# A change to a kernel

A Trainium2 kernel in raw Bass. Each change is traced through the code before it is run; then its result is given, and at the end why.

## The inputs

From the reference program:

~~~python
D_MODEL = 1024
BATCH = 1
SEQ = 1024
DEPTH = 1
DEC_BATCH = 8
DEC_SEQ = 1
PAST_LEN = 8192
PAGE_SIZE = 128
N_MEM = 256
D_MIX = D_MODEL
D_CONV = D_MIX // 2
D_GLA = D_MIX - D_CONV
CONV_W = 31
GLA_HEADS = 4
GLA_DK = D_GLA // 2 // GLA_HEADS
GLA_DV = D_GLA // GLA_HEADS
GLA_RANK = 16
GLA_TAU = 16.0
GLA_CHUNK = 16
XA_HEADS = 4
XA_HD = D_MODEL // XA_HEADS
D_FF = 4 * D_MODEL
EPS = 1e-6
D_IN = 2 * D_CONV + 2 * GLA_HEADS * GLA_DK + GLA_HEADS * GLA_DV + D_GLA + GLA_RANK
kernel_name = 'hybrid_conformer_gla_xattn_decoder_step'
_drawn_inputs = setup_inputs
def setup_inputs(seed: int = 0) -> dict:
    key = jax.random.key(seed)
    ks = jax.random.split(key, 32)
    f32 = jnp.float32
    def nrm(k, shape, scale):
        return scale * jax.random.normal(k, shape, f32)
    return {
        'x_prompt': nrm(ks[0], (BATCH, SEQ, D_MODEL), 1.0),
        'x_sample': nrm(ks[1], (DEC_BATCH, DEC_SEQ, D_MODEL), 1.0),
        'cache_conv': nrm(ks[2], (DEPTH, DEC_BATCH, CONV_W - 1, D_CONV), 0.5),
        'state_gla': nrm(ks[3], (DEPTH, DEC_BATCH, GLA_HEADS, GLA_DK, GLA_DV), 1.0),
        'cache_mem_k': nrm(ks[4], (DEPTH, DEC_BATCH, N_MEM, XA_HEADS, XA_HD), 1.0),
        'cache_mem_v': nrm(ks[5], (DEPTH, DEC_BATCH, N_MEM, XA_HEADS, XA_HD), 1.0),
        'mem_prompt': nrm(ks[6], (BATCH, N_MEM, D_MODEL), 1.0),
        'norm_mix_g': 1.0 + nrm(ks[7], (DEPTH, D_MODEL), 0.02),
        'w_in': nrm(ks[8], (DEPTH, D_MODEL, D_IN), D_MODEL ** -0.5),
        'w_alpha': nrm(ks[9], (DEPTH, GLA_RANK, GLA_HEADS * GLA_DK), GLA_RANK ** -0.5),
        'b_alpha': nrm(ks[10], (DEPTH, GLA_HEADS * GLA_DK), 0.1),
        'w_dw': nrm(ks[11], (DEPTH, CONV_W, D_CONV), CONV_W ** -0.5),
        'b_dw': nrm(ks[12], (DEPTH, D_CONV), 0.02),
        'conv_ln_g': 1.0 + nrm(ks[13], (DEPTH, D_CONV), 0.02),
        'conv_ln_b': nrm(ks[14], (DEPTH, D_CONV), 0.02),
        'gla_norm_g': 1.0 + nrm(ks[15], (DEPTH, GLA_DV), 0.02),
        'w_out': nrm(ks[16], (DEPTH, D_MIX, D_MODEL), D_MIX ** -0.5),
        'norm_xa_g': 1.0 + nrm(ks[17], (DEPTH, D_MODEL), 0.02),
        'mem_norm_g': 1.0 + nrm(ks[18], (DEPTH, D_MODEL), 0.02),
        'w_xq': nrm(ks[19], (DEPTH, D_MODEL, D_MODEL), D_MODEL ** -0.5),
        'w_xk': nrm(ks[20], (DEPTH, D_MODEL, D_MODEL), D_MODEL ** -0.5),
        'w_xv': nrm(ks[21], (DEPTH, D_MODEL, D_MODEL), D_MODEL ** -0.5),
        'w_xo': nrm(ks[22], (DEPTH, D_MODEL, D_MODEL), D_MODEL ** -0.5),
        'norm_ffn_g': 1.0 + nrm(ks[23], (DEPTH, D_MODEL), 0.02),
        'w_up': nrm(ks[24], (DEPTH, D_MODEL, D_FF), D_MODEL ** -0.5),
        'w_down': nrm(ks[25], (DEPTH, D_FF, D_MODEL), D_FF ** -0.5),
        'final_g': 1.0 + nrm(ks[26], (D_MODEL,), 0.02),
    }
def setup_inputs(seed=0):
    import zlib
    import numpy as np
    out = dict(_drawn_inputs(seed))
    spreads = {}
    factors = {'b_dw': 3.599,
     'conv_ln_g': 5.849,
     'conv_ln_b': 7.665,
     'gla_norm_g': 6.857,
     'norm_xa_g': 8.0,
     'mem_norm_g': 2.897,
     'norm_ffn_g': 3.363,
     'final_g': 2.745}
    for name, (base, spread) in spreads.items():
        noise = np.random.default_rng([zlib.crc32(name.encode()), seed]).standard_normal(out[name].shape)
        drawn = base * np.exp(spread * noise) if base else spread * noise
        out[name] = __import__('jax').numpy.asarray(drawn.astype(out[name].dtype))
    for name, factor in factors.items():
        out[name] = (out[name] * factor).astype(out[name].dtype)
    return out
~~~

## The kernel

This version passes the check below. Parts that the changes do not touch are left out, as marked.

~~~python
from contextlib import ExitStack
import concourse.bass as bass
from concourse import mybir
F32 = mybir.dt.float32
F32R = mybir.dt.float32r
I8 = mybir.dt.int8
ALU = mybir.AluOpType
ACT = mybir.ActivationFunctionType
AX = mybir.AxisListType.X
P = 128
D = 1024
KT = D // P
SEQ = 1024
NS = 8
T = NS + SEQ
NB = 3
CB = T // NB
MEM = 256
EPS = 1e-6
DC = 512
CT = DC // P
CW = 31
H = 4
DK = 64
DV = 128
RANK = 16
TAU = 16.0
C = 128
NC_ = SEQ // C
HD = 256
FG = 4
T_KV = 0
T_IN = 16
N_IN = 21
I_A, I_K, I_Q, I_V, I_R = 8, 9, 11, 13, 17
T_OUT = T_IN + N_IN
# ... lines 37 to 41 left out
N_TAPS = CT * CW
ORDER = [("kv", n) for n in range(4)]
for _i in range(12):
    ORDER += [("in", _i), ("kv", 4 + _i)]
ORDER += [("in", _i) for _i in range(12, N_IN)]
# ... lines 47 to 61 stand in the diff
MISC = {name: n for n, name in enumerate(name for p in sorted(AFTER) for name in AFTER[p])}
TAPS_DVE = [(m, w) for m in (0, 2, 3) for w in range(CW)]
TAPS_POOL = [(1, w) for w in range(CW)]
def taps_after(p):
    def upto(q):
        first, last = PLACE["in", 1] + 1, PLACE["in", 12]
# ... lines 68 to 74 left out
P_BDW, P_LNG, P_LNB, P_GLAG, P_BAL = 40, 44, 48, 52, 53
P_WDW = 55
NPAR = P_WDW + CT * CW
def build(nc, a, o):
    names = ExitStack()
    with names:
        base = (nc.sbuf_base + 31) // 32 * 32
        def at(name, offset, shape, dt=F32):
            return nc.alloc_sbuf_tensor_at(name, shape, dt, offset=base + offset)
        def sem(name):
            return names.enter_context(nc.semaphore(name))
        SPLIT = KT * 2 * T * 4
        a_op = at("a_op", 0, [P, KT, 2, T], F32R)
        o1 = SPLIT
        w_split = at("w_split", o1, [P, 2, 2, KT, P], F32R)
        o1 += 2 * 2 * KT * P * 4
        w_raw = at("w_raw", o1, [P, 2, KT, P])
# ... lines 92 to 98 left out
        tmp = at("tmp", o1, [P, 2, T])
# ... lines 100 to 102 left out
        ones = at("ones", o1 + 512, [P, P])
        par = at("par", o1 + 1024, [P, NPAR])
# ... lines 105 to 107 left out
        walpha = at("walpha", o2, [RANK, 2 * P])
        o2 += 1024
        small = at("small", o2, [P, 192])
# ... lines 111 to 118 left out
        o_q = o_y + CT * T * 4
# ... lines 120 to 125 left out
        conv_smp = at("conv_smp", o_cs, [P, CT, NS, CW])
        conv_y = at("conv_y", o_y, [P, CT, T])
        q_t = at("q_t", o_q, [P, 2, T])
        k_t = at("k_t", o_k, [P, 2, T])
        la = at("la", o_z, [P, 2, T])
        v_tok = at("v_tok", o_v, [P, NC_, DC])
        r_t = at("r_t", o_r, [P, H, T])
# ... lines 133 to 135 left out
        x_in = at("x_in", o_y, [P, KT, T])
# ... lines 137 to 141 left out
        msq = at("msq", o_z, [P, KT, MEM])
        sc_t = at("sc_t", o_u, [P, 2, NC_, 2, C])
# ... lines 144 to 150 stand in the diff
        kv = at("kv", ox, [P, 2, 2, 4, MEM], F32R)
        pt = at("pt", ox + 16384, [P, 2, 2, 512], F32R)
        ex = at("ex", ox + 24576, [P, NC_, MEM])
        qzs = at("qzs", o1, [P, KT, 320])
        pz = at("pz", o1 + KT * 320 * 4, [P, 2, H, 80])
        o_cache = o1 + KT * 320 * 4 + 2560
        NCS = 6
# ... lines 158 to 160 left out
        PS = [names.enter_context(nc.psum_tensor(f"ps{i}", [P, NB, 512], F32)) for i in range(2)]
        M = [names.enter_context(nc.psum_tensor(f"m{i}", [P, 512], F32)) for i in range(2)]
        x_part = [sem(f"x_part{i}") for i in range(4)]
# ... lines 164 to 167 left out
        conv_st, conv_lo, gla_lo = sem("conv_st"), sem("conv_lo"), sem("gla_lo")
        zero_s, qzero = sem("zero_s"), sem("qzero")
        goo_s = sem("goo_s")
        vsp, vb_in, smp_s = sem("vsp"), sem("vb_in"), sem("smp_s")
        kx_s2, xr = sem("kx_s2"), [sem("xr0"), sem("xr1")]
        par_in, x_in_s, wa_in, cs_in, st_in = (sem(n) for n in ("par_in", "x_in_s", "wa_in", "cs_in", "st_in"))
        consts, eps_s = sem("consts"), sem("eps_s")
        w_in = [sem("w_in0"), sem("w_in1")]
        w_hi, w_lo = sem("w_hi"), sem("w_lo")
        tile_done = sem("tile_done")
        ps_free = sem("ps_free")
        op_hi, op_lo = sem("op_hi"), sem("op_lo")
# ... lines 180 to 186 left out
        sig_s, u_s, silu_s = sem("sig_s"), sem("u_s"), sem("silu_s")
# ... lines 188 to 190 left out
        yn_s = sem("yn_s")
        lsub_s, lexp_s, lev_s, pp_s, sel_s = (sem(n) for n in ("lsub_s", "lexp_s", "lev_s", "pp_s", "sel_s"))
        qk_in_s, kx_s, qi_s, kt_s, ktr_s, kvp_s, dec_s, st_s, go_s, gor_s = (sem(n) for n in (
            "qk_in_s", "kx_s", "qi_s", "kt_s", "ktr_s", "kvp_s", "dec_s", "st_s", "go_s", "gor_s"))
        ks_s, ksr_s, vb_s, ov_s, stn_s, os_s, osr_s, sdec_s = (sem(n) for n in (
            "ks_s", "ksr_s", "vb_s", "ov_s", "stn_s", "os_s", "osr_s", "sdec_s"))
        gsq_s, gn_s, gnr_s, grs_s, gm_s = (sem(n) for n in ("gsq_s", "gn_s", "gnr_s", "grs_s", "gm_s"))
# ... lines 198 to 207 left out
        def cols(ap):
            return ap.rearrange("p (b c) -> p b c", b=NB)
        def pcols(i):
            return PS[i][:, :, 0:CB]
        def prompt(t2):
            return t2[:, :, NS:T]
        def o_cols(h):
            return small[:, 160:192].rearrange("p (a s b) -> p a s b", a=2, b=2)[:, h // 2, :, h % 2]
        NR = NC_ // 2
# ... lines 217 to 222 left out
        def wait_read(eng, name):
            _, b, n = misc(name)
            eng.wait_ge(misc_free[b], n + 1)
        def unit(u):
# ... lines 227 to 234 left out
        v_spill = nc.dram_tensor("v_spill", (NS, DC), F32, kind="Internal").ap()
        x_spill = nc.dram_tensor("x_spill", (P, KT, T), F32, kind="Internal").ap()
        block = names.enter_context(nc.Block())
        @block.sync
        def _(sp):
            sp.dma_start(m_raw[:, 0:4, :], a["mem"][:, 0:4, :]).then_inc(m_part[0], 16)
# ... lines 241 to 247 stand in the diff
            sp.dma_start(m_raw[:, 4:8, :], a["mem"][:, 4:8, :]).then_inc(m_part[1], 16)
            load_w(1, 1, False)
            for t in range(2, T_XO + 2):
                load_w(t, t % 2)
                for q in range(4):
                    if t == PLACE["kv", 2 * q + 1] + 4:
                        sp.wait_ge(ps_free, PLACE["kv", 2 * q + 1] + 1)
# ... lines 255 to 313 left out
        def _(gp):
            n = 0
            def link(ins):
                nonlocal n
                n += 1
                ins.then_inc(link_g, 1)
                gp.wait_ge(link_g, n)
# ... lines 321 to 329 left out
            for l, s in enumerate(LEVELS):
# ... lines 331 to 333 left out
                link(gp.affine_select(out=odd, in_=odd, compare_op=ALU.is_ge, fill=0.0,
                                      base=0, pattern=[[-2 * s, nb], [0, s]], channel_multiplier=1))
                link(gp.affine_select(out=odd, in_=odd, compare_op=ALU.is_ge, fill=0.0,
                                      base=s if s == 1 else s - 1, pattern=[[2 * s, nb], [0, s]], channel_multiplier=-1))
            link(gp.memset(keep[:, :], 1))
# ... lines 339 to 346 stand in the diff
                ee, eo = even_odd(tmp[:, pair, 0:SEQ], s)
                if u == 2:
                    gp.wait_ge(yn_s, CT)
                if u >= 4:
                    wait_full(gp, ("unit", u - 2, 1))
                if s == 1:
                    gp.tensor_tensor(ee, bo, be, ALU.subtract).then_inc(lsub_s, 1)
                    gp.memset(eo, 0.0).then_inc(lsub_s, 1)
# ... lines 355 to 360 left out
            for p in range(T_OUT):
                lo(p + 2, p % 2)
                for j in range(*taps_after(p)[1]):
                    m, w = TAPS_POOL[j]
                    gp.wait_ge(prod_s, j + 1)
                    if w == 0:
                        gp.engine_nop().then_inc(pool_tap, 1)
# ... lines 368 to 378 stand in the diff
                    if u >= 2 and u + 2 < N_UNITS:
                        level_sub(u + 2)
            for m in range(CT):
                gp.wait_ge(op_hi, 16 + m + 1)
                gp.tensor_tensor(a_op[:, m, 1, :], conv_y[:, m, :], a_op[:, m, 0, :].bitcast(F32), ALU.subtract).then_inc(conv_lo, 1)
            gp.wait_ge(dec_s, 2)
            gp.wait_ge(smp_s, 1)
            gp.wait_ge(vb_in, 64)
# ... lines 387 to 391 left out
            for pair in range(2):
                db = small[:, 16 + pair * NS:16 + (pair + 1) * NS].unsqueeze(2).broadcast_to([P, NS, DV])
                s3 = st_smp[:, pair, :].rearrange("p (s v) -> p s v", s=NS)
# ... lines 395 to 405 left out
        def _(act):
            n = 0
            def link(ins):
                nonlocal n
                n += 1
                ins.then_inc(link_a, 1)
                act.wait_ge(link_a, n)
            def w_high(t, slot, count=None):
                if isinstance(t, int) and t >= N_T:
                    return
                act.wait_ge(w_in[slot], ((t // 2) if isinstance(t, int) else count) * 16 + 16)
                if not isinstance(t, int) or t >= 2:
                    act.wait_ge(tile_done, t - 1)
                act.activation(w_split[:, slot, 0, :, :], w_raw[:, slot, :, :], ACT.Copy).then_inc(w_hi, 1)
            def norm(k, n_sums, width=None):
                blocks = [(b * CB, CB) for b in range(NB)] if width is None else [(0, width)]
                for j, (c0, w) in enumerate(blocks):
                    act.wait_ge(sum_s, n_sums + j + 1)
                    act.activation(rstd[:, c0:c0 + w], M[j % 2][:, 0:w], ACT.Ln, bias=small[:, 128:129],
                                   scale=1.0 / D).then_inc(sumr_s, 1)
# ... lines 426 to 442 stand in the diff
            w_high(1, 1)
            act.wait_ge(eps_s, 1)
            act.wait_ge(sum_s, 1)
            act.activation(m_rstd[:, :], M[0][:, 0:MEM], ACT.Ln, bias=small[:, 128:129], scale=1.0 / D).then_inc(sumr_s, 1)
            act.wait_ge(sumr_s, 1)
            act.activation(m_rstd[:, :], m_rstd[:, :], ACT.Exp, scale=-0.5).then_inc(rstd_s, 1)
            def square(src, dst_first, j, n0):
                if j == 0:
                    act.activation(acc[:, :], src, ACT.Square).then_inc(sq_s, 1)
                else:
                    if j >= 3:
                        act.wait_ge(acc_s, n0 + j - 1)
                    act.activation(tmp[:, j % 2, :], src, ACT.Square).then_inc(sq_s, 1)
            for k in range(KT):
                if k % 2 == 0:
# ... lines 458 to 466 stand in the diff
            def read(name, src, dst, **kw):
                bank, b, _ = misc(name)
                wait_full(act, name)
# ... lines 470 to 480 stand in the diff
                    m, w = TAPS_POOL[j]
                    tap = par[:, P_WDW + m * CW + w:P_WDW + m * CW + w + 1]
# ... lines 483 to 487 left out
                    if w == 0:
                        act.activation(conv_y[:, m, NS:T], conv_in[:, m, w:w + SEQ], ACT.Identity,
                                       bias=par[:, P_BDW + m:P_BDW + m + 1], scale=tap).then_inc(prod_s, 1)
# ... lines 491 to 501 left out
                for name in AFTER.get(p, ()):
# ... lines 503 to 514 left out
                    if name[0] == "mean":
                        j = name[1]
                        read(name, lambda b: b[:, 0:CB], tmp[:, 0, j * CB:(j + 1) * CB], scale=1.0 / DC)
                        if j == NB - 1:
                            for m in range(CT):
# ... lines 520 to 522 left out
                                dst = acc[:, :] if m == 0 else tmp[:, 1, :]
                                act.activation(dst, conv_y[:, m, :], ACT.Square).then_inc(lsq_s, 1)
                    if name[0] == "var":
# ... lines 526 to 528 left out
                        act.activation(tmp[:, 0, j * CB:(j + 1) * CB], bank[:, 0:CB], ACT.Ln,
                                       bias=small[:, 128:129], scale=1.0 / DC).then_inc(misc_free[b], 1)
                        if j == NB - 1:
                            wait_read(act, ("var", 1))
                            wait_read(act, ("var", 2))
                            act.activation(tmp[:, 0, :], tmp[:, 0, :], ACT.Exp, scale=-0.5).then_inc(lnr_s, 1)
                            level_exp(2)
                            level_exp(3)
                for u in UNITS_AFTER.get(p, ()):
# ... lines 538 to 555 stand in the diff
                act.activation(a_op[:, m, 0, :], conv_y[:, m, :], ACT.Copy).then_inc(op_hi, 1)
            for g in range(4):
                act.wait_ge(qi_s, 1)
                read(("kt", g), lambda b: b[:, :].rearrange("p (c a n) -> p c a n", c=2, a=2), k_in[:, 2 * g:2 * g + 2, :, :])
            for r in range(NR):
# ... lines 561 to 582 stand in the diff
                act.wait_ge(ps_free, t + 1)
                if gain is not None:
                    act.activation(b_op[:, m, 0, :], x_res[:, m, :], ACT.Copy,
                                   scale=par[:, gain + m:gain + m + 1]).then_inc(op_hi, 1)
                square(x_res[:, m, :], None, m, n_sq)
# ... lines 588 to 664 left out
                act.dma_start(o["y"][:, m, :], x_res[:, m, :]).then_inc(out_s, 16)
# ... lines 666 to 683 stand in the diff
            def no_wait(k):
                return None
            def sums(need, n_sums, width=None):
                pe.wait_ge(acc_s, need)
                for j, (c0, w) in enumerate(ALL if width is None else [(0, width)]):
# ... lines 689 to 696 left out
            def mv_turn(g):
                def ops(bank):
                    for j in range(2):
                        for mt in range(2):
                            last = pe.transpose(bank[:, (2 * mt + j) * P:(2 * mt + j + 1) * P],
# ... lines 702 to 742 left out
            for p in range(T_OUT):
# ... lines 744 to 755 left out
                for name in AFTER.get(p, ()):
# ... lines 757 to 768 left out
                    if name[0] == "var":
                        pe.wait_ge(lacc_s, CT)
                        channel_sum(*name)
                    if name[0] == "unit":
                        unit_scores(*name[1:])
# ... lines 774 to 781 stand in the diff
                    pe.wait_ge(st_s, 4 * (c - 1))
                for pair in range(2):
# ... lines 784 to 801 stand in the diff
                        last = pe.matmul(dst, v_tok[:, c, h * DV:(h + 1) * DV], sc_t[:, pair, c, par_, :], start=True, stop=(c == 0))
                        if c >= 1:
# ... lines 804 to 809 stand in the diff
                for pair in range(2):
                    for s in range(NS):
                        j = pair * NS + s
                        last = pe.matmul(bank[:, 2 * j:2 * j + 2], st_smp[:, pair, s * DV:(s + 1) * DV],
# ... lines 814 to 834 stand in the diff
                    tile_product(t, t % 2, b_op, ALL, wait_lo(16) if t == T_XQ else no_wait)
# ... lines 836 to 838 left out
            for h in range(H):
# ... lines 840 to 930 left out
        def _(dve):
            n = 0
            def link(ins):
                nonlocal n
                n += 1
                ins.then_inc(link_v, 1)
                dve.wait_ge(link_v, n)
            dve.memset(small[:, 128:129], EPS).then_inc(eps_s, 1)
            def low(dst, src, gain, hi, sem_, need):
                dve.wait_ge(sem_, need)
                if gain is None:
                    return dve.tensor_tensor(dst, src, hi.bitcast(F32), ALU.subtract)
                return dve.scalar_tensor_tensor(out=dst, in0=src, scalar=gain, in1=hi.bitcast(F32),
                                                op0=ALU.mult, op1=ALU.subtract)
# ... lines 945 to 949 left out
            def kv_evac(n):
                p = PLACE["kv", n]
                dve.wait_ge(tile_done, p + 1)
                if n == 0:
                    dve.wait_ge(rstd_s, 1)
                g = n // 2
                if n < 8:
                    dst = m_out[:, g % 2, n % 2, :]
                    if g >= 2 and n % 2 == 0:
                        dve.wait_ge(kvst, 16 * (g - 1))
                else:
                    dst = mvt[:, g % 2, n % 2, :]
                    if g >= 6 and n % 2 == 0:
                        wait_full(dve, ("mv", g - 6))
                dve.tensor_tensor(dst, PS[p % 2][:, 0, 0:MEM], m_rstd[:, :], ALU.mult).then_inc(ps_free, 1)
# ... lines 965 to 978 stand in the diff
                src = conv_in[:, m, w:w + SEQ]
                t_ = par[:, P_WDW + m * CW + w:P_WDW + m * CW + w + 1]
                if w == 0:
                    link(dve.tensor_scalar(dst, src, t_, par[:, P_BDW + m:P_BDW + m + 1], ALU.mult, ALU.add))
                else:
                    link(dve.scalar_tensor_tensor(out=dst, in0=src, scalar=t_, in1=dst, op0=ALU.mult, op1=ALU.add))
            def level_mul(u):
# ... lines 986 to 996 left out
                for par_ in range(2):
                    rows = slice(DK * par_, DK * (par_ + 1))
                    s_ = max(s, 1)
                    dst = qz[u % 2][rows, :].rearrange("p (c a n s) -> p c a n s", c=NC_, a=2, s=s_)[:, :, par_, :, :]
# ... lines 1001 to 1006 left out
            def level_select(u, g):
# ... lines 1008 to 1010 left out
                wait_full(dve, ("unit", u, g))
                dst = sc_t[:, pair, 4 * g:4 * g + 4, :, :].rearrange("p c a (n e s) -> p (c a) n e s", e=2, s=s_)
                e = 0 if l == 0 else 1
                mk = even_odd(mask[:, l, :], s_)[e].unsqueeze(1).broadcast_to([P, 8, C // (2 * s_), s_])
# ... lines 1015 to 1020 stand in the diff
                    dve.wait_ge(tile_done, p + 1)
                    if i == 0:
                        dve.wait_ge(rstd_s, 2)
                        link(dve.memset(conv_in[:, :, 0:CW - 1], 0.0))
# ... lines 1025 to 1045 left out
                    elif i < I_R:
# ... lines 1047 to 1053 left out
                        dve.tensor_tensor(cols(r_t[:, 2 + m % 2, :]), ps, cols(rstd[:, :]), ALU.mult).then_inc(ps_free, 1)
                    else:
                        if i == I_R:
                            dve.wait_ge(pool_tap, CW)
                        if i >= I_R + 2:
                            wait_full(dve, ("v", 3, 2))
# ... lines 1060 to 1065 stand in the diff
                        bank, bk, _ = misc(("z", j))
                        wait_full(dve, ("z", j))
                        dve.tensor_scalar(la[:, pair, b * CB:(b + 1) * CB], bank[:, 0:CB],
                                          par[:, P_BAL + pair:P_BAL + pair + 1], None, ALU.add).then_inc(misc_free[bk], 1)
                if kind == "in" and i == I_Q:
# ... lines 1071 to 1076 left out
                if kind == "in" and i == I_V:
                    link(dve.tensor_copy(small[:, 64:80].rearrange("p (a s) -> p a s", a=2), k_t[:, :, 0:NS]))
                    link(dve.memset(small[:, 80:112], 0.0))
                    for par_ in range(2):
                        rows = slice(DK * par_, DK * (par_ + 1))
                        dst = small[rows, 80:112].rearrange("p (a s b) -> p a s b", a=2, b=2)[:, :, :, par_]
# ... lines 1083 to 1100 stand in the diff
                        dve.tensor_tensor(conv_y[:, m, :], conv_y[:, m, :], tmp[:, 0, :], ALU.subtract).then_inc(mean_s, 1)
                    for m in range(CT):
                        dve.wait_ge(lsq_s, m + 1)
                        if m == 0:
                            dve.engine_nop().then_inc(lacc_s, 1)
# ... lines 1106 to 1112 stand in the diff
                    dve.wait_ge(conv_st, 32)
                    for u in range(2):
                        link(dve.memset(qz[u][:, :], 0.0) if u else dve.memset(qz[0], 0.0))
                    level_mul(0)
                for u in UNITS_AFTER.get(p, ()):
# ... lines 1118 to 1120 left out
                    if u + 1 < N_UNITS and u != 0:
                        level_mul(u + 1)
# ... lines 1123 to 1138 stand in the diff
                    kvp = PS[0][p0:p0 + DK, c % 2, h * DV:(h + 1) * DV]
                    if c == 0:
                        dve.tensor_copy(state[p0:p0 + DK, 0, pair, :], kvp).then_inc(st_s, 1)
                    else:
                        if h == 0:
                            dve.wait_ge(st_s, H * c)
                            dve.wait_ge(dec_s, 1)
# ... lines 1146 to 1170 stand in the diff
                if gain is not None:
                    low(b_op[:, m, 1, :], x_res[:, m, :], par[:, gain + m:gain + m + 1], b_op[:, m, 0, :],
                        op_hi, n_op + m + 1).then_inc(op_lo, 1)
# ... lines 1174 to 1282 left out
def kernel(x_prompt, x_sample, cache_conv, state_gla, cache_mem_k, cache_mem_v, mem_prompt, norm_mix_g, w_in,
# ... lines 1284 to 1309 left out
    par = np.concatenate([feat(mem_norm_g[0]), feat(norm_mix_g[0]), feat(norm_xa_g[0]), feat(norm_ffn_g[0]),
                          feat(final_g), feat(b_dw[0]), feat(conv_ln_g[0]), feat(conv_ln_b[0]),
                          feat(gla_norm_g[0]), feat(b_alpha[0]), wdw], axis=1)
# ... lines 1313 to 1329 left out
    ins = {k: nc.dram_tensor(f"in_{k}", v.shape, F32, kind="ExternalInput").ap() for k, v in arrays.items()}
# ... lines 1331 to 1342 left out
~~~

## The check

Each version is built for the chip and then run in the instruction-level simulator with its race detector on. The run must end, and the outputs must be finite and agree with the reference within bounds. A version can fail by a data race, a semaphore race, a deadlock, NaN or inf, wrong values, a read of memory that it has not written, or a refusal by the build. The simulator fills memory that was never written with NaN and refuses most reads of bytes that still belong to an earlier tile.

## Change 1, to the kernel above

~~~diff
--- before.py
+++ after.py
@@ -47,15 +47,16 @@
 PLACE = {what: t for t, what in enumerate(ORDER)}
 assert len(ORDER) == T_OUT
 N_UNITS = 2 * (len(LEVELS) + 1)
-UNITS_AFTER = {PLACE["in", 17]: range(0, 3), PLACE["in", 18]: range(3, 7), PLACE["in", 19]: range(7, N_UNITS)}
+UNITS_AFTER = {PLACE["in", 16]: range(0, 3), PLACE["in", 17]: range(3, 7), PLACE["in", 18]: range(7, 11),
+               PLACE["in", 19]: range(11, N_UNITS)}
 AFTER = {}
 for _g in range(4):
     AFTER.setdefault(PLACE["kv", 9 + 2 * _g] + 1, []).append(("mv", _g))
 AFTER.setdefault(PLACE["in", I_K], []).extend(("z", j) for j in range(2 * NB))
 for _m in range(4):
     AFTER.setdefault(PLACE["in", I_V + _m + 1], []).extend(("v", _m, g) for g in range(3))
-AFTER[PLACE["in", I_V + 2]].extend(("mean", b) for b in range(NB))
-AFTER[PLACE["in", I_V + 3]].extend(("var", b) for b in range(NB))
+AFTER[PLACE["in", I_V + 1]].extend(("mean", b) for b in range(NB))
+AFTER[PLACE["in", I_V + 2]].extend(("var", b) for b in range(NB))
 for _p, _us in UNITS_AFTER.items():
     AFTER.setdefault(_p, []).extend(("unit", u, g) for u in _us for g in range(2))
 AFTER[T_OUT - 1] = [("kt", g) for g in range(4)] + [("smp", 0)]
@@ -144,7 +145,8 @@
         qz = [acc[:, 0:SEQ], at("qz1", o_cs, [P, SEQ])]
         k_in = at("k_in", o_k, [P, NC_, 2, P])
         state = at("state", o_z, [P, NC_, 2, DV])
-        sq_t = at("sq_t", o_q, [P, H, T])
+        sq_t = at("sq_t", (KT - 2) * 2 * T * 4, [P, H, T])
+        lnv = at("lnv", o_q, [P, H, T])
         st_smp = tmp[:, :, 0:SEQ]
         vb = [acc[:, 0:NS * DV], at("vb1", o_cs, [P, NS * DV])]
         ox = o1 + SPLIT
@@ -241,7 +243,7 @@
             sp.dma_start(par[:, :], a["par"]).then_inc(par_in, 16)
             def load_w(t, slot, wait=True):
                 if wait:
-                    sp.wait_ge(w_lo, t - 1)
+                    sp.wait_ge(w_lo, t * 2 - 2)
                 src = WT[t] if isinstance(t, int) else WT[bass.ds(t, 1)].rearrange("a p k n -> (a p) k n")
                 sp.dma_start(w_raw[:, slot, :, :], src).then_inc(w_in[slot], 16)
             load_w(0, 0, False)
@@ -339,8 +341,10 @@
             gp.memset(keep[:, :].rearrange("p (c n) -> p c n", n=C)[:, :, 0:1], 0).then_inc(consts, 1)
             def lo(t, slot):
                 gp.wait_ge(w_hi, t + 1)
-                gp.tensor_tensor(w_split[:, slot, 1, :, :], w_raw[:, slot, :, :],
-                                 w_split[:, slot, 0, :, :].bitcast(F32), ALU.subtract).then_inc(w_lo, 1)
+                for k in (0, KT // 2):
+                    part = slice(k, k + KT // 2)
+                    gp.tensor_tensor(w_split[:, slot, 1, part, :], w_raw[:, slot, part, :],
+                                     w_split[:, slot, 0, part, :].bitcast(F32), ALU.subtract).then_inc(w_lo, 1)
             def level_sub(u):
                 l, pair, s = unit(u)
                 be, bo = even_odd(la[:, pair, NS:T], s)
@@ -368,11 +372,11 @@
                     else:
                         gp.wait_ge(pool_tap, j)
                         gp.tensor_tensor(conv_y[:, m, NS:T], conv_y[:, m, NS:T], prod[:, j % 2, 0:SEQ], ALU.add).then_inc(pool_tap, 1)
-                if p == PLACE["in", I_V + 1]:
+                if p == PLACE["in", I_V]:
                     gp.wait_ge(dve_tap, 1)
                     gp.wait_ge(conv_st, 32)
                     gp.memset(sc_t[:, :, :, :, :], 0.0).then_inc(zero_s, 1)
-                if p == PLACE["in", I_V + 3]:
+                if p == PLACE["in", I_V + 2]:
                     level_sub(2)
                     level_sub(3)
                 for u in UNITS_AFTER.get(p, ()):
@@ -426,17 +430,19 @@
                 act.wait_ge(sumr_s, n_sums + len(blocks))
                 w = blocks[-1][0] + blocks[-1][1]
                 act.activation(rstd[:, 0:w], rstd[:, 0:w], ACT.Exp, scale=-0.5).then_inc(rstd_s, 1)
-            act.dma_start(x_in[:, 0:2, :], a["x"][:, 0:2, :]).then_inc(x_part[0], 16)
-            for i in range(1, 4):
+            def load_x(i):
                 act.dma_start(x_in[:, 2 * i:2 * i + 2, :], a["x"][:, 2 * i:2 * i + 2, :]).then_inc(x_part[i], 16)
-            act.dma_start(walpha[:, :], a["w_alpha"]).then_inc(wa_in, 16)
-            act.dma_start(conv_smp[:, :, :, :], a["conv_cache"]).then_inc(cs_in, 16)
             act.wait_ge(par_in, 16)
+            load_x(0)
             for k in range(KT):
                 if k % 4 == 0:
                     act.wait_ge(m_part[k // 4], 16)
                 if k == 4:
                     w_high(0, 0)
+                    for i in range(1, 4):
+                        load_x(i)
+                    act.dma_start(walpha[:, :], a["w_alpha"]).then_inc(wa_in, 16)
+                    act.dma_start(conv_smp[:, :, :, :], a["conv_cache"]).then_inc(cs_in, 16)
                 act.activation(m_op[:, k, 0, :], m_raw[:, k, :], ACT.Copy,
                                scale=par[:, G_MEM + k:G_MEM + k + 1]).then_inc(op_hi, 1)
             act.activation(msq[:, :, :], m_raw[:, :, :], ACT.Square).then_inc(sq_s, 1)
@@ -458,9 +464,10 @@
                     act.wait_ge(x_part[k // 2], 16)
                 act.activation(a_op[:, k, 0, :], x_in[:, k, :], ACT.Copy,
                                scale=par[:, G_MIX + k:G_MIX + k + 1]).then_inc(op_hi, 1)
-                square(x_in[:, k, :], None, k, 1)
                 if k % 2 == 1:
                     w_high(2 + k // 2, (k // 2) % 2)
+            for k in range(KT):
+                square(x_in[:, k, :], None, k, 1)
             def level_exp(u):
                 act.wait_ge(lsub_s, 2 * (u - 1))
                 act.activation(tmp[:, u % 2, 0:SEQ], tmp[:, u % 2, 0:SEQ], ACT.Exp, scale=1.0 / TAU).then_inc(lexp_s, 1)
@@ -470,11 +477,21 @@
                 act.activation(dst, src(bank), ACT.Copy, **kw).then_inc(misc_free[b], 1)
             for p in range(T_OUT):
                 kind, i = ORDER[p]
+                if p == T_OUT - 1:
+                    act.wait_ge(kx_s, 1)
+                    act.activation(tmp[:, :, 0:SEQ], tmp[:, :, 0:SEQ], ACT.Exp, scale=1.0 / TAU).then_inc(kx_s2, 1)
+                    last = prompt(la).rearrange("p a (c n) -> p a c n", n=C)[:, :, :, C - 1]
+                    act.activation(small[:, 0:16].rearrange("p (a c) -> p a c", a=2), last, ACT.Exp,
+                                   scale=1.0 / TAU).then_inc(dec_s, 1)
+                    act.activation(small[:, 16:32].rearrange("p (a s) -> p a s", a=2), la[:, :, 0:NS], ACT.Exp,
+                                   scale=1.0 / TAU).then_inc(dec_s, 1)
+                    act.wait_ge(dec_s, 2)
+                    act.activation(prompt(la), prompt(la), ACT.Exp, scale=1.0 / TAU).then_inc(kx_s2, 1)
                 if p >= 4:
+                    w_high(p + 2, p % 2)
                     if kind == "in" and i < 8 and i % 2 == 1:
                         act.wait_ge(ps_free, p + 1)
                         act.activation(tmp[:, 1, :], tmp[:, 1, :], ACT.Sigmoid).then_inc(sig_s, 1)
-                    w_high(p + 2, p % 2)
                     if p == 4:
                         norm(1, 1)
                 for j in range(*taps_after(p)[1]):
@@ -538,18 +555,10 @@
                     if u >= 2 and u + 2 < N_UNITS:
                         level_exp(u + 2)
                 if p == PLACE["in", I_R]:
+                    act.wait_ge(yn_s, CT)
                     for m in range(CT):
                         act.activation(conv_y[:, m, :], conv_y[:, m, :], ACT.Silu, bias=par[:, P_LNB + m:P_LNB + m + 1],
                                        scale=par[:, P_LNG + m:P_LNG + m + 1]).then_inc(ysil_s, 1)
-            act.wait_ge(kx_s, 1)
-            act.activation(tmp[:, :, 0:SEQ], tmp[:, :, 0:SEQ], ACT.Exp, scale=1.0 / TAU).then_inc(kx_s2, 1)
-            last = prompt(la).rearrange("p a (c n) -> p a c n", n=C)[:, :, :, C - 1]
-            act.activation(small[:, 0:16].rearrange("p (a c) -> p a c", a=2), last, ACT.Exp,
-                           scale=1.0 / TAU).then_inc(dec_s, 1)
-            act.activation(small[:, 16:32].rearrange("p (a s) -> p a s", a=2), la[:, :, 0:NS], ACT.Exp,
-                           scale=1.0 / TAU).then_inc(dec_s, 1)
-            act.wait_ge(dec_s, 2)
-            act.activation(prompt(la), prompt(la), ACT.Exp, scale=1.0 / TAU).then_inc(kx_s2, 1)
             act.wait_ge(tile_done, T_OUT)
             for m in range(CT):
                 act.wait_ge(ysil_s, m + 1)
@@ -561,22 +570,29 @@
                 act.wait_ge(go_s, r + 1)
                 act.activation(sc_t[:, :, 2 * r:2 * r + 2, 1, :], go_bank[r % 2][1][:, :].rearrange(
                     "p (c a n) -> p a c n", c=2, a=2), ACT.Copy).then_inc(goo_s, 1)
-            act.wait_ge(gor_s, NR)
-            act.wait_ge(goo_s, NR)
-            for h in range(H):
-                act.activation(sq_t[:, h, NS:T].rearrange("p (c n) -> p c n", n=C), sc_t[:, h // 2, :, h % 2, :],
-                               ACT.Square).then_inc(gsq_s, 1)
+                act.wait_ge(goo_s, r + 1)
+                act.wait_ge(gor_s, r + 1)
+                for pair in range(2):
+                    dst = sq_t[:, 2 * pair:2 * pair + 2, NS + 2 * C * r:NS + 2 * C * (r + 1)]
+                    act.activation(dst.rearrange("p b (c n) -> p c b n", n=C), sc_t[:, pair, 2 * r:2 * r + 2, :, :],
+                                   ACT.Square).then_inc(gsq_s, 1)
             act.wait_ge(osr_s, 1)
             for h in range(H):
                 act.activation(sq_t[:, h, 0:NS], o_cols(h), ACT.Square).then_inc(gsq_s, 1)
             for h in range(H):
-                act.wait_ge(gn_s, h + 1)
-                act.activation(cols(sq_t[:, h, :]), PS[0][:, :, 0:CB], ACT.Ln, bias=small[:, 128:129],
-                               scale=1.0 / DV).then_inc(gnr_s, 1)
-                act.wait_ge(gnr_s, h + 1)
-                act.activation(sq_t[:, h, :], sq_t[:, h, :], ACT.Exp, scale=-0.5).then_inc(grs_s, 1)
+                for j in range(NB):
+                    n_ = NB * h + j
+                    act.wait_ge(gn_s, n_ + 1)
+                    act.activation(lnv[:, h, j * CB:(j + 1) * CB], M[n_ % 2][:, 0:CB], ACT.Ln, bias=small[:, 128:129],
+                                   scale=1.0 / DV).then_inc(gnr_s, 1)
+            act.wait_ge(gn_s, NB * H)
+            for h in range(H):
+                act.wait_ge(gnr_s, NB * (h + 1))
+                act.activation(sq_t[:, h, :], lnv[:, h, :], ACT.Exp, scale=-0.5).then_inc(grs_s, 1)
             for h in range(H):
                 act.wait_ge(gm_s, 3 * (h + 1))
+                if h >= 2:
+                    act.wait_ge(gla_lo, h - 1 if h == 2 else h)
                 act.activation(a_op[:, CT + h, 0, :], sq_t[:, h, :], ACT.Copy).then_inc(op_hi, 1)
             act.wait_ge(gst, 32)
             def residual_tile(t, m, gain, n_op, n_sq):
@@ -666,18 +682,20 @@
             act.wait_ge(out_s, 16 * KT)
         @block.tensor
         def _(pe):
-            def tile_product(t, slot, src, blocks, k_wait):
-                pe.wait_ge(w_lo, t + 1)
-                if not isinstance(t, int) or t >= 2:
-                    pe.wait_ge(ps_free, t - 1)
+            def tile_product(t, slot, src, blocks, k_wait, ks=range(KT)):
                 ps = PS[slot]
-                for k in range(KT):
+                for k in ks:
+                    if k == 0 and (not isinstance(t, int) or t >= 2):
+                        pe.wait_ge(ps_free, t - 1)
+                    if k % (KT // 2) == 0:
+                        pe.wait_ge(w_lo, t * 2 + (1 + k // (KT // 2)))
                     k_wait(k)
                     for j, (wp, xp) in enumerate(((0, 0), (0, 1), (1, 0))):
                         for b, (c0, w) in enumerate(blocks):
                             last = pe.matmul(ps[:, b, 0:w], w_split[:, slot, wp, k, :], src[:, k, xp, c0:c0 + w],
                                              start=(k == 0 and j == 0), stop=(k == KT - 1 and j == 2))
-                last.then_inc(tile_done, 1)
+                if ks[-1] == KT - 1:
+                    last.then_inc(tile_done, 1)
             ALL = [(b * CB, CB) for b in range(NB)]
             def wait_lo(n0):
                 return lambda k: pe.wait_ge(op_lo, n0 + k + 1)
@@ -774,8 +792,7 @@
             pe.wait_ge(qi_s, 1)
             for g in range(4):
                 key_turn(g)
-            pe.wait_ge(ps_free, T_OUT)
-            for c in range(NC_):
+            def chunk_sum(c):
                 if c % 2 == 0:
                     wait_read(pe, ("kt", c // 2))
                 if c >= 2:
@@ -784,18 +801,16 @@
                     last = pe.matmul(PS[0][:, c % 2, pair * 256:(pair + 1) * 256], k_in[:, c, pair, :],
                                      v_tok[:, c, pair * 256:(pair + 1) * 256], start=True, stop=True)
                 last.then_inc(kvp_s, 1)
-            wait_read(pe, ("unit", N_UNITS - 1, 0))
-            wait_read(pe, ("unit", N_UNITS - 1, 1))
-            pe.wait_ge(qi_s, 2)
-            for r in range(NR):
-                pe.wait_ge(st_s, 4 * (2 * r + 1) if r else 4 * NC_ - 4 * 6)
-                if r == 1:
-                    pe.wait_ge(st_s, 4 * NC_)
+            def outputs(r):
+                if r >= 1:
+                    pe.wait_ge(st_s, 4 * (2 * r + 1))
                 if r >= 2:
                     pe.wait_ge(gor_s, r - 1)
                     pe.wait_ge(goo_s, r - 1)
                 for j in range(4):
                     c, pair = 2 * r + j // 2, j % 2
+                    if r == 0 and c == 1:
+                        pe.wait_ge(st_s, 4)
                     for par_ in range(2):
                         h, p0 = 2 * pair + par_, DK * par_
                         dst = go_bank[r % 2][par_][:, j * C:(j + 1) * C]
@@ -804,6 +819,22 @@
                             last = pe.matmul(dst, state[p0:p0 + DK, c - 1, pair, :],
                                              q_t[p0:p0 + DK, pair, NS + C * c:NS + C * (c + 1)], start=False, stop=True)
                 last.then_inc(go_s, 1)
+            pe.wait_ge(ps_free, T_OUT)
+            for g in range(2):
+                wait_read(pe, ("unit", N_UNITS - 1, g))
+            for c in range(4):
+                chunk_sum(c)
+            pe.wait_ge(qi_s, 2)
+            for r in range(NR):
+                outputs(r)
+                for c in (2 * r + 4, 2 * r + 5):
+                    if c < NC_:
+                        chunk_sum(c)
+            def wait_conv(k):
+                pe.wait_ge(conv_lo, k + 1)
+            pe.wait_ge(gor_s, NR)
+            pe.wait_ge(goo_s, NR)
+            tile_product(T_OUT, T_OUT % 2, a_op, ALL, wait_conv, range(0, CT))
             pe.wait_ge(stn_s, 2)
             pe.wait_ge(smp_s, 1)
             def sample_out(bank):
@@ -814,21 +845,21 @@
                                          small[:, 80 + 2 * j:82 + 2 * j], start=True, stop=True)
                 return last
             fill(("smp", 0), sample_out)
-            for h in range(H):
-                pe.wait_ge(gsq_s, H + h + 1)
-                if h >= 1:
-                    pe.wait_ge(gnr_s, h)
-                for j in range(NB):
-                    last = pe.matmul(PS[0][:, j, 0:CB], ones[:, :], sq_t[:, h, j * CB:(j + 1) * CB], start=True, stop=True)
-                last.then_inc(gn_s, 1)
-            def wait_mix(k):
-                if k < CT:
-                    pe.wait_ge(conv_lo, k + 1)
-                else:
-                    pe.wait_ge(gla_lo, k - CT + 1)
-            for m in range(KT):
+            pe.wait_ge(gsq_s, 2 * NR + H)
+            wait_read(pe, ("smp", 0))
+            for n_ in range(H * NB):
+                h, j = divmod(n_, NB)
+                if n_ >= 2:
+                    pe.wait_ge(gnr_s, n_ - 1)
+                pe.matmul(M[n_ % 2][:, 0:CB], ones[:, :], sq_t[:, h, j * CB:(j + 1) * CB], start=True, stop=True).then_inc(gn_s, 1)
+            def wait_gla(k):
+                pe.wait_ge(gla_lo, k - CT + 1)
+            tile_product(T_OUT + 1, (T_OUT + 1) % 2, a_op, ALL, no_wait, range(0, CT))
+            for t in (T_OUT, T_OUT + 1):
+                tile_product(t, t % 2, a_op, ALL, wait_gla, range(CT, KT))
+            for m in range(2, KT):
                 t = T_OUT + m
-                tile_product(t, t % 2, a_op, ALL, wait_mix if m == 0 else no_wait)
+                tile_product(t, t % 2, a_op, ALL, no_wait)
             def q_tiles(h):
                 for j in range(2):
                     t = T_XQ + 2 * h + j
@@ -965,14 +996,15 @@
             for k in range(KT):
                 low(a_op[:, k, 1, :], x_in[:, k, :], par[:, G_MIX + k:G_MIX + k + 1], a_op[:, k, 0, :],
                     op_hi, 8 + k + 1).then_inc(op_lo, 1)
+                if k % 2 == 0:
+                    kv_evac(k // 2)
+            for k in range(KT):
                 dve.wait_ge(sq_s, 1 + k + 1)
                 if k == 0:
                     dve.engine_nop().then_inc(acc_s, 1)
                 else:
                     dve.wait_ge(acc_s, 1 + k)
                     dve.tensor_tensor(acc[:, :], acc[:, :], tmp[:, k % 2, :], ALU.add).then_inc(acc_s, 1)
-                if k % 2 == 0:
-                    kv_evac(k // 2)
             def tap(j):
                 m, w = TAPS_DVE[j]
                 dst = conv_y[:, m, NS:T]
@@ -1015,6 +1047,16 @@
                 dve.copy_predicated(dst[:, :, :, e, :], mk, bank[:, :].rearrange("p (x n s) -> p x n s", x=8, s=s_)).then_inc(misc_free[b], 1)
             for p in range(4, T_OUT):
                 kind, i = ORDER[p]
+                if p == T_OUT - 1:
+                    b4 = prompt(la).rearrange("p a (c n) -> p a c n", n=C)
+                    endb = b4[:, :, :, C - 1:C].broadcast_to([P, 2, NC_, C])
+                    kx = tmp[:, :, 0:SEQ]
+                    dve.tensor_tensor(kx.rearrange("p a (c n) -> p a c n", n=C), endb, b4, ALU.subtract).then_inc(kx_s, 1)
+                    dve.wait_ge(kx_s2, 1)
+                    dve.tensor_tensor(kx, kx, prompt(k_t), ALU.mult).then_inc(qi_s, 1)
+                    dve.wait_ge(kx_s2, 2)
+                    dve.tensor_tensor(prompt(q_t), prompt(q_t), prompt(la), ALU.mult).then_inc(qi_s, 1)
+                    dve.wait_ge(qi_s, 2)
                 if kind == "kv":
                     kv_evac(i)
                 else:
@@ -1060,6 +1102,13 @@
                         dve.tensor_tensor(cols(r_t[:, i - I_R, :]), ps, cols(rstd[:, :]), ALU.mult).then_inc(ps_free, 1)
                 for j in range(*taps_after(p)[0]):
                     tap(j)
+                if kind == "in" and i == 7:
+                    for m in range(CT):
+                        wd = par[:, P_WDW + m * CW:P_WDW + (m + 1) * CW].unsqueeze(1).broadcast_to([P, NS, CW])
+                        pr = tmp[:, 0, 0:NS * CW].rearrange("p (s w) -> p s w", s=NS)
+                        link(dve.tensor_tensor(pr, conv_smp[:, m, :, :], wd, ALU.mult))
+                        link(dve.tensor_reduce(conv_y[:, m, 0:NS], pr, AX, ALU.add))
+                        link(dve.tensor_scalar(conv_y[:, m, 0:NS], conv_y[:, m, 0:NS], par[:, P_BDW + m:P_BDW + m + 1], None, ALU.add))
                 if kind == "in" and i == I_K:
                     for j in range(2 * NB):
                         pair, b = divmod(j, NB)
@@ -1083,18 +1132,12 @@
                         link(dve.tensor_copy(dst, q_t[rows, :, 0:NS]))
                     dve.engine_nop().then_inc(smp_s, 1)
                     dve.engine_nop().then_inc(dve_tap, 1)
-                    for m in range(CT):
-                        wd = par[:, P_WDW + m * CW:P_WDW + (m + 1) * CW].unsqueeze(1).broadcast_to([P, NS, CW])
-                        pr = tmp[:, 0, 0:NS * CW].rearrange("p (s w) -> p s w", s=NS)
-                        link(dve.tensor_tensor(pr, conv_smp[:, m, :, :], wd, ALU.mult))
-                        link(dve.tensor_reduce(conv_y[:, m, 0:NS], pr, AX, ALU.add))
-                        link(dve.tensor_scalar(conv_y[:, m, 0:NS], conv_y[:, m, 0:NS], par[:, P_BDW + m:P_BDW + m + 1], None, ALU.add))
-                if kind == "in" and i == I_V + 1:
+                if kind == "in" and i == I_V:
                     dve.wait_ge(pool_tap, CW)
                     link(dve.tensor_tensor(acc[:, :], conv_y[:, 0, :], conv_y[:, 1, :], ALU.add))
                     link(dve.tensor_tensor(acc[:, :], acc[:, :], conv_y[:, 2, :], ALU.add))
                     dve.tensor_tensor(acc[:, :], acc[:, :], conv_y[:, 3, :], ALU.add).then_inc(y_s, 1)
-                if kind == "in" and i == I_V + 2:
+                if kind == "in" and i == I_V + 1:
                     for b in range(NB):
                         wait_read(dve, ("mean", b))
                     for m in range(CT):
@@ -1106,7 +1149,7 @@
                         else:
                             dve.wait_ge(lacc_s, m)
                             dve.tensor_tensor(acc[:, :], acc[:, :], tmp[:, 1, :], ALU.add).then_inc(lacc_s, 1)
-                if kind == "in" and i == I_V + 3:
+                if kind == "in" and i == I_V + 2:
                     dve.wait_ge(lnr_s, 1)
                     for m in range(CT):
                         dve.tensor_tensor(conv_y[:, m, :], conv_y[:, m, :], tmp[:, 0, :], ALU.mult).then_inc(yn_s, 1)
@@ -1123,16 +1166,7 @@
                     elif u == 0:
                         level_mul(1)
                     level_select(u, 1)
-            b4 = prompt(la).rearrange("p a (c n) -> p a c n", n=C)
-            endb = b4[:, :, :, C - 1:C].broadcast_to([P, 2, NC_, C])
-            kx = tmp[:, :, 0:SEQ]
-            dve.tensor_tensor(kx.rearrange("p a (c n) -> p a c n", n=C), endb, b4, ALU.subtract).then_inc(kx_s, 1)
-            dve.wait_ge(kx_s2, 1)
-            dve.tensor_tensor(kx, kx, prompt(k_t), ALU.mult).then_inc(qi_s, 1)
-            dve.wait_ge(kx_s2, 2)
-            dve.tensor_tensor(prompt(q_t), prompt(q_t), prompt(la), ALU.mult).then_inc(qi_s, 1)
-            dve.wait_ge(qi_s, 2)
-            for c in range(NC_):
+            def state_after(c):
                 dve.wait_ge(kvp_s, c + 1)
                 for h in range(H):
                     p0, pair = DK * (h % 2), h // 2
@@ -1146,25 +1180,33 @@
                         dve.scalar_tensor_tensor(out=state[p0:p0 + DK, c, pair, :], in0=state[p0:p0 + DK, c - 1, pair, :],
                                                  scalar=small[p0:p0 + DK, pair * NC_ + c:pair * NC_ + c + 1], in1=kvp,
                                                  op0=ALU.mult, op1=ALU.add).then_inc(st_s, 1)
+            for c in range(4):
+                state_after(c)
             for r in range(NR):
                 dve.wait_ge(go_s, r + 1)
                 dve.tensor_copy(sc_t[:, :, 2 * r:2 * r + 2, 0, :], go_bank[r % 2][0][:, :].rearrange(
                     "p (c a n) -> p a c n", c=2, a=2)).then_inc(gor_s, 1)
+                for c in (2 * r + 4, 2 * r + 5):
+                    if c < NC_:
+                        state_after(c)
             bank, b, _ = misc(("smp", 0))
             wait_full(dve, ("smp", 0))
             dve.tensor_copy(small[:, 160:192], bank[:, 0:32]).then_inc(osr_s, 1)
-            for h in range(H):
-                dve.wait_ge(grs_s, h + 1)
-                dve.wait_ge(osr_s, 1)
-                s3 = sq_t[:, h, NS:T].rearrange("p (c n) -> p c n", n=C)
-                dve.tensor_tensor(s3, s3, sc_t[:, h // 2, :, h % 2, :], ALU.mult).then_inc(gm_s, 1)
-                dve.tensor_tensor(sq_t[:, h, 0:NS], sq_t[:, h, 0:NS], o_cols(h), ALU.mult).then_inc(gm_s, 1)
-                dve.wait_ge(silu_s, h + 1)
-                dve.wait_ge(gm_s, 3 * h + 2)
-                dve.scalar_tensor_tensor(out=sq_t[:, h, :], in0=sq_t[:, h, :], scalar=par[:, P_GLAG:P_GLAG + 1],
-                                         in1=r_t[:, h, :], op0=ALU.mult, op1=ALU.mult).then_inc(gm_s, 1)
-            for h in range(H):
-                low(a_op[:, CT + h, 1, :], sq_t[:, h, :], None, a_op[:, CT + h, 0, :], op_hi, 20 + h + 1).then_inc(gla_lo, 1)
+            for h in range(H + 1):
+                if h < H:
+                    dve.wait_ge(grs_s, h + 1)
+                    dve.wait_ge(osr_s, 1)
+                    s3 = sq_t[:, h, NS:T].rearrange("p (c n) -> p c n", n=C)
+                    dve.tensor_tensor(s3, s3, sc_t[:, h // 2, :, h % 2, :], ALU.mult).then_inc(gm_s, 1)
+                    dve.tensor_tensor(sq_t[:, h, 0:NS], sq_t[:, h, 0:NS], o_cols(h), ALU.mult).then_inc(gm_s, 1)
+                    dve.wait_ge(silu_s, h + 1)
+                    dve.wait_ge(gm_s, 3 * h + 2)
+                    dve.scalar_tensor_tensor(out=sq_t[:, h, :], in0=sq_t[:, h, :], scalar=par[:, P_GLAG:P_GLAG + 1],
+                                             in1=r_t[:, h, :], op0=ALU.mult, op1=ALU.mult).then_inc(gm_s, 1)
+                if h >= 1:
+                    if h == 3:
+                        dve.wait_ge(gla_lo, 2)
+                    low(a_op[:, CT + h - 1, 1, :], sq_t[:, h - 1, :], None, a_op[:, CT + h - 1, 0, :], op_hi, 20 + h).then_inc(gla_lo, 1)
             def residual_tile(t, m, gain, n_op, n_sq):
                 dve.wait_ge(tile_done, t + 1)
                 dve.tensor_tensor(cols(x_res[:, m, :]), cols(x_res[:, m, :]), pcols(t % 2), ALU.add).then_inc(ps_free, 1)
~~~

### Trace

1. The diff, in order.
 - `UNITS_AFTER`, `mean`, `var`: score units start one tile earlier (in16), as do mean (in14) and var (in15); MISC order.
 - `sq_t` moves onto `a_op`; `lnv` takes `o_q`.
 - `load_w`, `lo`, `tile_product`: `w_lo` counts two per tile; `ks` splits a tile.
 - Pool: `sc_t` memset at I_V, `level_sub(2)`, `(3)` at I_V+2.
 - ACT and DVE start: x loads later, squares after all operand copies.
 - ACT and DVE: decay block moves to p = 36; Silu gains `yn_s`.
 - PE, ACT, DVE: chunk sums interleaved with outputs (`PS[0]`, `go_bank`, `st_s`, `gor_s`, `goo_s`); tiles 37 and 38 split; gate norm in `M`; new `gsq_s`, `gn_s`, `gnr_s` counts; a pipelined `gla_lo`.
 - DVE: sample convolution at i == 7.

2. Places. T_OUT = 16 + 21 = 37. In-tile i sits at 4 + 2i for i < 12, then in12 = 28, in13 = 29, in17 = 33, in20 = 36.

3. `w_lo`. `load_w(t)` overwrites the slot of tile t-2, whose last increment makes 2(t-1) = `t * 2 - 2`. For t = 2 that is 2. PE waits `2t+1` at k = 0 and `2t+2` at k = 4, the two halves of tile t. The split products of 37 and 38 give 75/76 and 77/78. `tile_done` moves only when `ks[-1] == KT - 1`, so 37 then 38. Counts agree.

4. Start-up. Can ACT's later squares lock? `w_high(2)` to `w_high(5)` wait tile_done 1 to 4. Tile 2 needs ps_free 1 and tile 3 ps_free 2, from `kv_evac(0)` and `kv_evac(1)` at DVE k = 0 and 2, whose `low` needs only op_hi 9 to 11. Squares come after. The old DVE already ran `kv_evac(3)` (tile_done 4) before its last accumulate, so PE's x sums already had to follow tile 3. For `square`, j = 3 waits acc_s 3, given after j = 1 freed `tmp[:, 1]`. `par_in` is waited before the x load, and each pair of x tiles keeps its `x_part` wait. This closes.

5. Sample convolution at i == 7. It reads `conv_smp` after the in7 branch, where the fourth value is formed; that branch is left out. `tmp[:, 0]` is reused on the same DVE queue, and each of the three steps is linked. `conv_y[:, m, 0:NS]` is disjoint from the taps at `NS:T`. No printed line contradicts the early position.

6. LayerNorm shift. DVE's taps end at in12 and Pool's at in13, so at in13 `pool_tap >= CW` is reachable and `y_s` follows. Mean at in14 feeds DVE's `lsq_s`/`lacc_s` work there. Var at in15 waits `lacc_s` CT, ACT gives `lnr_s`, and DVE gives `yn_s`. Pool's `level_sub(2)` waits `yn_s` CT, and ACT's `level_exp(2)` waits `lsub_s` 2 after it has already issued `lnr_s`. There is no cycle, and `tmp[:, 0]` is free when Pool writes it. The Pool memset at p = 29 waits `dve_tap`, which DVE gives at in13 after tile 29; that tile's `lo` was issued at p = 27. The `conv_st` store is in left-out SP lines, so its place cannot be checked. Silu at in17 now waits `yn_s`.

7. Decay block at p = 36. Units end at p = 35, so DVE's last `level_mul` read of `tmp` and `q_t` precedes it on the queue. ACT waits `kx_s`; DVE then waits `kx_s2` 1 and 2. ACT reaches `w_high(38)` (tile_done 37) only after these, and tile 36 needs `w_high(36)`, issued at p = 34. No cycle. ACT overwrites `prompt(la)` after `kx_s` and `dec_s` 2, so its readers are finished.

8. Chunk sums. PE runs chunks 0-3, outputs 0, chunks 4-5, outputs 1, chunks 6-7, outputs 2, outputs 3. DVE runs states 0-3, copy 0, states 4-5, copy 1, states 6-7, copies 2 and 3. Chunk c waits `st_s` 4(c-1), so state c-2 has left bank c%2: 4 for c = 2, 12 for c = 4, 24 for c = 7. Outputs r needs states up to 2r: r = 0 waits 4 before c = 1, r = 1 waits 12, r = 3 waits 28. Chunk 4 needs state 2, reached before DVE waits `go_s` 1. Chunk 6 waits 20 (state 4), which needs copy 0 only. No deadlock.

9. Do the output banks collide with the chunk banks? The old loop held r == 1 until `st_s` 4*NC_, and that wait is gone. The old order also had all four `kt` reads done before any output; now only kt 0 and 1 are waited before outputs 0. If `go_bank` held `PS[0]` bank 0 or 1, outputs 1 would write while states 4 or 5 are still unread. If it held `M`, kt 2 or 3 could be hit. The Trainium skill's PSUM page makes a shared bank and quadrant between engines a collision whatever the address. The definition of `go_bank` is left out. Four banks other than these exist: `PS[1]` 0-2 and `PS[0]` 2. `ps_free` T_OUT covers tile use of all of them. This stays open, and no fault follows from a printed line.

10. Tile 37 writes `PS[1]` after gor_s and goo_s 4, so any outputs there have been read. Tile 38 writes `PS[0]`. State 7 was read on DVE before copies 2 and 3, whose `gor_s` 4 is waited; the Trainium skill calls VectorE's queue strict FIFO, so that read precedes. The first halves read `a_op` 0-3 only, each k behind `conv_lo`.

11. `sq_t` at byte (6)(2)(T)(4) covers `a_op` k = 6, 7: `sq_t[h]` is k = 6 + h//2, part h%2, exactly 4T words. Squares start after ACT's `tile_done >= T_OUT`, so tile 36's reads are over. Each square waits both copies of its round; 8 + 4 increments give `gsq_s` 12 = 2*NR + H. Source and destination views are both [P, 2, 2, 128].

12. Gate norm in `M`. PE waits `smp` read, then n_ >= 2 waits gnr_s n_-1, so bank n_%2 is free. `Ln` goes to `lnv`, on q/k space whose PE readers precede `gn_s` 1. `Exp` overwrites `sq_t` only after gn_s 12, when every ones-matmul has read it.

13. In-place splitting. ACT h = 2 writes `a_op[6, 0]` = `sq_t[0]`, after gla_lo 1 (low 0 read it). Low 2 writes `a_op[6, 1]` = `sq_t[1]`: DVE waits gla_lo 2 and op_hi 23, so low 1 and ACT's copy 1 are done. ACT h = 3 writes `a_op[7, 0]` = `sq_t[2]` after gla_lo 3. Low 3 writes over its own input `sq_t[3]` element for element, after ACT's copy 3 (op_hi 24). Locks: low 2 needs ACT 2, which needs gm_s 9 and gla_lo 1; ACT 3 needs low 2 and gm_s 12, issued before low 2. None cycles. PE's `wait_gla` gates k = 4..7 one by one.

14. Weighing. The riskiest visible access is `sq_t` laid over `a_op`, closed by the `gla_lo` and gn_s waits of steps 12 and 13. What remains is the left-out `go_bank` with the dropped `st_s` 32 wait, which would be a race if the banks overlapped. Nothing printed shows that overlap, and the other counts agree. The forecast is a pass with that reservation.

Verdict before the run: it passes the check (chance of passing: 66 in 100).

### Result

The version deadlocked.

~~~text
DeadlockException: Deadlock detected!
simulate(): machine quiescent with 54 timeline(s) still parked — deadlock:
  core 0 I-1119: parked on SemWait { wait: SyncWait { sync_type: semaphore, id: 194, ant_name: Some("gn_s"), wait_mode: sem_ge_imm, wait_value: Some(1), wait_reg: None }, receive_overhead_ns: 8 }
  core 0 I-220: parked on SemWait { wait: SyncWait { sync_type: semaphore, id: 197, ant_name: Some("gm_s"), wait_mode: sem_ge_imm, wait_value: Some(12), wait_reg: None }, receive_overhead_ns: 0 }
  core 0 I-4212: parked on SemWait { wait: SyncWait { sync_type: semaphore, id: 108, ant_name: Some("misc_free0"), wait_mode: sem_ge_imm, wait_value: Some(33), wait_reg: None }, receive_overhead_ns: 29 }
[cut]
~~~

## Trying a fix

ACT is parked on `gn_s` 1, before its first gate-norm `Ln`. The wait for `misc_free0` 33 fits PE's new `wait_read(pe, ("smp", 0))`, which stands just before the matmuls that raise `gn_s`. `wait_read` asks for `misc_free[b]` at `n + 1`, but DVE's only read of that turn, the copy into `small[:, 160:192]`, increments `osr_s` and not `misc_free[b]`. The count therefore stays one short, PE issues no ones-matmul, and ACT never gets `gn_s` 1. The `gm_s` 12 wait is likely in a left-out line; it is downstream. The message is cut. Step 12 took the read as signalled. PE has to wait for the counter that the copy really raises, `osr_s` 1. An added `misc_free` increment would need a second DVE instruction. The other printed `wait_read` targets whose readers are visible do increment `misc_free`.

~~~diff
--- before.py
+++ after.py
@@ -847,5 +847,5 @@
             fill(("smp", 0), sample_out)
             pe.wait_ge(gsq_s, 2 * NR + H)
-            wait_read(pe, ("smp", 0))
+            pe.wait_ge(osr_s, 1)
             for n_ in range(H * NB):
                 h, j = divmod(n_, NB)
~~~

The DVE copy of the sample bank raises `osr_s` once, without needing `gn_s`, so PE passes and still writes `M[0]` only after that bank was read. `gsq_s` 12 already needs ACT's `osr_s` wait, so no new cycle arises. No count or space changes. The remaining risk is a fault that the deadlock hid: the left-out `go_bank`, the `sq_t` overlay, or left-out SP waits around the reload of x. The printed counts there agree. Chance of passing: 80 in 100.

The patched version passed the check.

The run confirms that the new wait in PE was the fault; no second one showed, though the patched version was not run on a chip. The patch cures the fault and gives up no part of the change and no overlap: `gsq_s` 12 already stands behind ACT's `osr_s` wait, so dropping the line should serve too. The run does not test that. The only printed wait that reaches `gm_s` 12 is ACT's at h = 3, which comes after its wait for `gn_s` 1, where ACT is parked, so the parked `gm_s` wait stands in a left-out line.

## Why change 1 failed

The rule that decides the case comes from the code: a wait needs an increment on its own semaphore. `("smp", 0)` is the last entry of `AFTER[T_OUT - 1]`, so no later turn on the bank could supply one.

Before the change nothing waited for that read through `misc_free`: the gate norm summed into `PS[0]`, and its `gsq_s` waits already followed ACT's wait on `osr_s`. The Trainium skill's page on hangs lists unsatisfiable semaphore waits as a cause, so a chip would hang too (not run).

The trace in hindsight. Step 12 went wrong. It wrote "PE waits `smp` read, then n_ >= 2 waits gnr_s n_-1" and took the helper's name as proof that the read raises its semaphore. ACT's `read` does end in `.then_inc(misc_free[b], 1)`, and DVE's z evacuations end in `.then_inc(misc_free[bk], 1)`, but each direct read of a bank has to be looked up by itself.

Step 14's "the other counts agree" was thus untrue for this wait. Step 1 also omitted `misc_free` from the semaphores touched by the gate norm.

Step 9's open question about `go_bank` played no part: the patched version keeps the same interleaving and the dropped `st_s` wait, and it passed.

To carry over. When a change adds a wait through a helper such as `wait_read`, expand it to its semaphore and value, then find the consumer's increment of that same semaphore. A last user of a bank may signal through another one.
